# A change to a kernel

A Trainium2 kernel in raw Bass. Each change is traced through the code before it is run; then its result is given, and at the end why.

## The inputs

From the reference program:

~~~python
D_MODEL = 1024
BATCH = 1
SEQ = 512
DEPTH = 1
DEC_BATCH = 8
DEC_SEQ = 1
PAST_LEN = 2048
PAGE_SIZE = 128
MLA_HEADS = 8
MLA_NOPE = 64
MLA_ROPE = 32
MLA_V = 64
MLA_Q_RANK = 384
MLA_KV_RANK = 256
MLA_ROW = MLA_KV_RANK + MLA_ROPE
DSA_HEADS = 8
DSA_KV_HEADS = 2
DSA_HEAD_DIM = 64
DSA_GROUP = DSA_HEADS // DSA_KV_HEADS
IDX_HEADS = 8
IDX_DIM = 64
TOPK_MAX = 256
D_MIX = MLA_HEADS * MLA_V + DSA_HEADS * DSA_HEAD_DIM
N_BUCKETS = 32
MAX_DISTANCE = 128
ROPE_THETA = 10000.0
D_FF = ((8 * D_MODEL + 3 * 256 - 1) // (3 * 256)) * 256
Q_BLOCK = 128
EPS = 1e-6
IN_SPLITS = (MLA_Q_RANK, MLA_KV_RANK, MLA_ROPE,
             DSA_HEADS * DSA_HEAD_DIM, DSA_KV_HEADS * DSA_HEAD_DIM, DSA_KV_HEADS * DSA_HEAD_DIM,
             IDX_HEADS * IDX_DIM, IDX_DIM, IDX_HEADS)
D_IN = sum(IN_SPLITS)
MLA_SCALE = (MLA_NOPE + MLA_ROPE) ** -0.5
DSA_SCALE = DSA_HEAD_DIM ** -0.5
IDX_SCALE = (IDX_DIM * IDX_HEADS) ** -0.5
kernel_name = 'hymba_mla_dsa_adaln_decode_step'
~~~

The reference program's inputs, by name, type and shape:

~~~text
x_prompt: float32 [1, 512, 1024]
x_sample: float32 [8, 1, 1024]
c_prompt: float32 [1, 1024]
c_sample: float32 [8, 1024]
cache_mla: float32 [1, 160, 128, 288]
cache_kv: float32 [1, 160, 128, 2, 2, 64]
cache_idx: float32 [1, 160, 128, 64]
page_table: int32 [8, 16]
rel_bias: float32 [32, 8]
w_ada: float32 [1, 1024, 6144]
b_ada: float32 [1, 6144]
g_norm_mix: float32 [1, 1024]
g_norm_ffn: float32 [1, 1024]
w_in: float32 [1, 1024, 2024]
g_q_lat: float32 [1, 384]
w_uq: float32 [1, 384, 8, 96]
g_kv_lat: float32 [1, 256]
w_ukv: float32 [1, 256, 8, 128]
g_mla_q_nope: float32 [1, 64]
g_mla_q_rope: float32 [1, 32]
g_mla_k_nope: float32 [1, 64]
g_mla_k_rope: float32 [1, 32]
g_dsa_q: float32 [1, 64]
g_dsa_k: float32 [1, 64]
g_out: float32 [1, 1024]
w_out: float32 [1, 1024, 1024]
w_ffn_in: float32 [1, 1024, 5632]
w_ffn_out: float32 [1, 2816, 1024]
~~~

## The kernel

This version passes the check below. Parts that the changes do not touch are left out, as marked.

~~~python
from contextlib import ExitStack
import numpy as np
import concourse.bass as bass
from concourse import mybir
F32 = mybir.dt.float32
F32R = mybir.dt.float32r
I32 = mybir.dt.int32
ALU = mybir.AluOpType
ACT = mybir.ActivationFunctionType
AXX = mybir.AxisListType.X
RMAX = bass.bass_isa.ReduceOp.max
RADD = bass.bass_isa.ReduceOp.add
D, SEQ, NB, PAST, PAGE = 1024, 512, 8, 2048, 128
NPG = PAST // PAGE
H, NOPE, ROPE, VD = 8, 64, 32, 64
QK = NOPE + ROPE
QR, KVR = 384, 256
ROW = KVR + ROPE
HD, IDX = 64, 64
TOPK_P, TOPK_S = min(256, SEQ // 4), min(256, (PAST + 1) // 4)
# ... lines 21 to 23 left out
T = SEQ + NB
HT = T // 2
KD = D // 128
KF = DFF // 128
MLA_SCALE = float(QK) ** -0.5
DSA_SCALE = float(HD) ** -0.5
IDX_SCALE = float(IDX * 8) ** -0.5
NEG = -1e30
TAKEN = -3e38
C_KV, C_KR, C_Q, C_K, C_V, C_QI, C_KI, C_WI = 384, 640, 672, 1184, 1312, 1440, 1952, 2016
G_MIX, G_FFN, G_OUT, G_QL, G_KVL, G_Q, G_KN, G_KR, G_DQ, G_DK, N_GAIN = 0, 8, 16, 24, 27, 29, 30, 30, 31, 32, 33
# ... lines 35 to 63 left out
    near = bucket(255 - np.arange(384))
    far = bucket(PAST - np.arange(PAST + 1))
    onehot = (np.concatenate([near, far])[None, :] == np.arange(NBUCK)[:, None]).astype(f)
    cext = np.zeros((128, 512), f)
# ... lines 68 to 89 left out
def build(nc, a, o):
    U = units()
    stack = ExitStack()
    with stack as ctx:
        place = {}
        def sb(name, shape, dt=F32):
            place[name] = (nc.sbuf_base + 31) // 32 * 32
            return ctx.enter_context(nc.sbuf_tensor(name, shape, dt))
# ... lines 98 to 100 left out
        def sem(name):
            if name not in sems:
                sems[name] = ctx.enter_context(nc.semaphore(name))
            return sems[name]
# ... lines 105 to 107 left out
        r1 = sb("r1", [128, 8320])
        qiz = sb("qiz", [128, 8, T])
        wring = sb("wring", [128, 5632])
        latT = sb("latT", [128, 2, T])
        kT = sb("kT", [128, T])
        vT = sb("vT", [128, T])
# ... lines 114 to 116 left out
        msk = sb("msk", [128, 1152])
# ... lines 118 to 122 left out
        gT = sb("gT", [128, N_GAIN + 48])
        epsc = sb("epsc", [128, 1])
        cext = sb("cext", [128, 512])
        wtok = sb("wtok", [128, 5, 8])
        psA = ctx.enter_context(nc.psum_tensor("psA", [128, 2, 2, 512], F32))
        psV = ctx.enter_context(nc.psum_tensor("psV", [128, 2, 2, 512], F32))
        ident, flip, ones = mats[:, 0, :], mats[:, 1, :], mats[:, 2, :]
        block64, block96, rot96 = mats[:, 3, :], mats[0:QK, 4, 0:QK], mats[0:QK, 5, 0:QK]
        qcat, kcat, qz = wide[:, 0:8, :], wide[:, 8:16, :], wide[:, 16:24, :]
# ... lines 132 to 139 left out
        sqx = r1[:, 0:KD * T].rearrange("p (k t) -> p k t", k=KD)
        sq = r1[:, 0:4 * T].rearrange("p (k t) -> p k t", k=4)
        raw = r1[:, 4 * T:6 * T].rearrange("p (k t) -> p k t", k=2)
        sd = r1[:, 8 * T:10 * T].rearrange("p (k t) -> p k t", k=2)
# ... lines 144 to 148 left out
        grow = r1[:, 7824:7856]
        hsq = [wring[:, x * 768:(x + 1) * 768] for x in range(2)]
# ... lines 151 to 157 stand in the diff
        A_SS = nA; nA += 1
# ... lines 159 to 170 left out
        IQ = [(qt, h) for qt in range(1, 4) for h in range(H)]
        STEP = [("q", t) for t in range(5)] + [("k", t) for t in range(4)]
        V_H = nV; nV += len(STEP)
        A_IQ, A_B = [], []
# ... lines 175 to 180 left out
        V_BIAS = nV; nV += 3
# ... lines 182 to 190 left out
        AT = [(g, qt, h) for g in range(2) for qt in range(4) for h in range(H)]
        A_PT, V_S = nA, nV
# ... lines 193 to 196 left out
        A_KD, V_SD = nA, nV
        nA += 4 * NB; nV += 2
# ... lines 199 to 205 stand in the diff
        nA += PADA; nV += PADV
        A_G, V_U = nA, nV
# ... lines 208 to 213 left out
        sS = r1[:, 3072:4608].rearrange("p (s n) -> p s n", s=3)
        sP = r1[:, 4608:6144].rearrange("p (s n) -> p s n", s=3)
# ... lines 216 to 221 stand in the diff
        by_sample = lambda x: wring[:, x * 136:(x + 1) * 136].rearrange("p (b s) -> p b s", b=NB)
        sct, key_i, key_hi, key_lo, above, equal, before = (by_sample(x) for x in range(7))
        as_int = lambda w: w.bitcast(I32)
        thr, cand, step_up, counts, room = (wring[:, 952 + 8 * x:960 + 8 * x] for x in range(5))
# ... lines 226 to 231 stand in the diff
        w1 = r1[:, 7168:8320]
# ... lines 233 to 237 left out
        small = sb("small", [128, 64])
# ... lines 239 to 246 left out
        ukT = hflat[0:64, 0:2048].rearrange("p (k n) -> p k n", k=2)
# ... lines 248 to 253 stand in the diff
        kx = [psV[:, x, :, 0:260] for x in range(2)]
        lps = [psA[:, x, 0, :] for x in range(2)]
        krps, ropeps, latp = psA[:, 0, 1, :], psA[:, 1, 1, 0:128], psA[:, 1, 1, 0:256]
        sq2 = [wring[:, 3072 + x * 512:3584 + x * 512] for x in range(2)]
        krow, krT, ropeS = wflat[:, 11264:11776], wring[:, 4096:4608], wring[:, 4608:4736]
        heads = lambda w: w.rearrange("p (h d) -> p h d", h=H)
# ... lines 260 to 276 left out
        odT = wflat[:, 10752:10816].rearrange("p (b h) -> p b h", b=NB)
# ... lines 278 to 283 stand in the diff
        yt = hT[:].rearrange("p a t -> p (a t)")[:, 0:2048].rearrange("p (s n) -> p s n", s=2)
# ... lines 285 to 312 left out
        sa = lambda n: psA[:, n % 2]
        sv = lambda n: psV[:, n % 2]
# ... lines 315 to 337 stand in the diff
        lat_turned, lat_high, lat_split, kx_full, kx_squared, kx_dotted, page_sums, ss_ready = (sem(x) for x in (
# ... lines 339 to 352 stand in the diff
        down_w = [sem(f"down_w{s}") for s in range(4)]
        down_used, w_high, w_split, x_high, x_split, a_high, a_split = (sem(x) for x in ("down_used", "w_high", "w_split", "x_high", "x_split", "a_high", "a_split"))
        h_squared, h_summed, h_root, h_ready, tab_loaded, gback_set = (sem(x) for x in ("h_squared", "h_summed", "h_root", "h_ready", "tab_loaded", "gback_set"))
# ... lines 356 to 462 left out
        def sp_tail(sp):
            wo = a["w_out"][0].rearrange("(k p) n -> p k n", p=128)
            wf = a["w_ffn_in"][0].rearrange("(k p) n -> p k n", p=128)
# ... lines 466 to 472 stand in the diff
            load(3, wo, 3 * 128)
# ... lines 474 to 511 left out
        def pe_program(pe):
# ... lines 513 to 752 left out
            for u in range(-1, NA + 2):
# ... lines 754 to 759 left out
                if u % 2 == 1 and 0 < u < NA:
                    pe.wait_ge(cnt_ready, u // 2 + 1)
                    pe.matmul(totals[:, 0:8], ones, counts, start=True, stop=True, skip_group_check=True).then_inc(cnt_total, 1)
                if 1 <= u <= NA:
# ... lines 764 to 782 stand in the diff
            pe.matmul(totals[:, 8:16], ones, ends[:, 0:8], start=True, stop=True, skip_group_check=True)
            pe.matmul(totals[:, 16:24], earlier, ends[:, 8:16], start=True, stop=True, skip_group_check=True).then_inc(cnt_total, 1)
            pe_decode(pe)
            pe_tail(pe)
        def pe_decode(pe):
# ... lines 788 to 815 left out
            def rope_turn(b):
# ... lines 817 to 822 stand in the diff
            def rope_product(b):
                pe.wait_ge(kr_taken, b + 1)
                if b >= 2:
                    pe.wait_ge(lat_out, b - 1)
                for c in range(4):
                    mm = pe.matmul(ropeps[:, c * 32:(c + 1) * 32], krT[:, c * 128:(c + 1) * 128], qrope[:, b, :], start=True, stop=True,
                                   skip_group_check=True)
                mm.then_inc(rope_full, 1)
            def weigh(b):
                pe.wait_ge(pm_ready, b + 1)
                pe.wait_ge(rope_taken, min(b + 2, NB))
                for j in range(NPG + 1):
                    rows = pgs[:, b % 2, j, 0:KVR] if j < NPG else tok[:, 4, 0:KVR]
# ... lines 836 to 845 stand in the diff
                b, j = divmod(m, NPG)
# ... lines 847 to 851 left out
                if j == 3:
# ... lines 853 to 858 stand in the diff
            pe.wait_ge(lat_out, NB)
            for k in range(2):
                for b in range(NB):
                    c = k * 64 + b * 8
                    mm = pe.matmul(sa(n)[:, 0, c:c + 8], olb[:, b, k * 128:(k + 1) * 128], sel[:, 64:72], start=True, stop=True,
                                   skip_group_check=True)
# ... lines 865 to 867 left out
            for h in range(H):
                for k in range(2):
                    mm = pe.matmul(sv(V_OV)[(h % 2) * 64:(h % 2) * 64 + 64, 0, (h // 2) * 8:(h // 2) * 8 + 8],
                                   wukv[:, k, h * 128 + 64:(h + 1) * 128], olT[:, k, :].rearrange("p (b h) -> p h b", b=NB)[:, h, :],
                                   start=(k == 0), stop=(k == 1), skip_group_check=True)
# ... lines 873 to 879 stand in the diff
# ... lines 880 to 919 left out
            for t in range(NB):
# ... lines 921 to 927 left out
                pe.matmul(psV[0:8, par, 1, 0:128], ptb[0:NB, par, NPG, :], tok[0:NB, 4, 416:544], start=False, stop=True,
                          skip_group_check=True).then_inc(d_pv, 1)
# ... lines 930 to 932 left out
            for b in range(NB):
# ... lines 934 to 947 stand in the diff
# ... lines 948 to 962 left out
# ... lines 963 to 969 stand in the diff
# ... lines 970 to 1010 left out
        def act_program(act):
# ... lines 1012 to 1121 left out
            def put_back(x):
                what, t = STEP[x]
# ... lines 1124 to 1130 stand in the diff
                if x < len(STEP):
# ... lines 1132 to 1155 left out
            A(ssnew[:], ssnew[:], ACT.Sqrt, scale=1.0 / NOPE, bias=epsc[0:NB]).then_inc(ssn_root, 1)
            act.wait_ge(idx_acc, len(IQ))
# ... lines 1158 to 1163 stand in the diff
                    g, qt, h = AT[u]
                    W = (qt + 1) * 128
# ... lines 1166 to 1184 stand in the diff
            A = nc.scalar.activation
# ... lines 1186 to 1214 left out
            def exps(b):
                act.wait_ge(shifted, b + 1)
                A(pm[b % 2], pm[b % 2], ACT.Exp, scale=MLA_SCALE).then_inc(p_exp, 1)
# ... lines 1218 to 1225 stand in the diff
            for m in range(G):
                b, j = divmod(m, NPG)
# ... lines 1228 to 1230 left out
                if j == 1:
# ... lines 1232 to 1237 stand in the diff
                        if b + 1 < NB:
# ... lines 1239 to 1254 left out
            for x in range(3):
                act.wait_ge(a_full, A_PD + x + 1)
                dst, rows = (ptd[:, x * 8:x * 8 + 8, :].rearrange("p j r -> p (j r)"), 128) if x < 2 else (ptd[0:NB, 16, :], NB)
                A(dst, sa(A_PD + x)[0:rows, 0, 0:(512 if x < 2 else 64)], ACT.Identity).then_inc(a_free, 1)
            for t, b in enumerate(V_ORDER):
                act.wait_ge(d_pv, t + 1)
                A(od[:, b, :], psV[0:8, t % 2, 1, 0:128], ACT.Identity).then_inc(d_out, 1)
            act.wait_ge(a_full, A_OD + 1)
# ... lines 1263 to 1275 stand in the diff
            act.wait_ge(a_full, A_SS2 + 1)
            A(halves(sd[:, 0, :]), sa(A_SS2)[:, :, 0:HT], ACT.Sqrt, scale=1.0 / D, bias=epsc[:]).then_inc(a_free, 1)
# ... lines 1278 to 1294 left out
        def dve_program(v):
# ... lines 1296 to 1311 left out
            def win_low(n):
# ... lines 1313 to 1320 stand in the diff
                    ada_bias(c - 1)
# ... lines 1322 to 1434 left out
            v.wait_ge(idx_acc, len(IQ))
# ... lines 1436 to 1443 stand in the diff
                v.tensor_copy(toep[:, j * 1024:(j + 1) * 1024], sv(n).rearrange("p b n -> p (b n)")).then_inc(v_free, 1)
# ... lines 1445 to 1457 left out
            for p0, c in ((0, 0), (64, 8)):
                for odd in range(2):
                    v.tensor_copy(w1v[p0:p0 + 64, :, c + odd:c + 8:2],
                                  qiz[odd * 64:odd * 64 + 64, odd:8:2, SEQ:T].rearrange("p h b -> p b h")).then_inc(w1_ready, 1)
# ... lines 1462 to 1467 stand in the diff
            v.wait_ge(v_full, V_WC + 1)
# ... lines 1469 to 1492 left out
            v.wait_ge(a_free, A_AQ + 1)
# ... lines 1494 to 1499 stand in the diff
            v.tensor_scalar(small[:, 41:42], small[:, 8:9], 0.0, None, ALU.mult).then_inc(irel_ready, 1)
            v.wait_ge(v_full, V_ISW + 1)
            v.tensor_copy(sct[:, :, 0:NPG].rearrange("p b (x two) -> p x b two", two=2),
# ... lines 1503 to 1516 stand in the diff
                link(v.tensor_scalar(as_int(key_i), as_int(sct), 31, -2 ** 31, ALU.arith_shift_right, ALU.bitwise_or))
                link(v.tensor_tensor(as_int(key_i), as_int(sct), as_int(key_i), ALU.bitwise_xor))
                link(v.tensor_scalar(as_int(above), as_int(key_i), 16, 0xFFFF, ALU.arith_shift_right, ALU.bitwise_and))
# ... lines 1520 to 1526 stand in the diff
                    link(v.tensor_scalar(cand, thr, bit, None, ALU.add))
                    link(v.tensor_tensor(above, keys, over(cand), ALU.is_ge))
                    v.tensor_reduce(counts, above, AXX, ALU.add).then_inc(cnt_ready, 1)
                    yield
                    v.wait_ge(cnt_total, k + 1)
                    link(v.tensor_scalar(step_up, totals[:, 0:8], TOPK_S - 0.5, bit, ALU.is_gt, ALU.mult))
                    link(v.tensor_tensor(thr, thr, step_up, ALU.add))
                    if k == 15:
                        link(v.tensor_tensor(above, key_hi, over(thr), ALU.is_gt))
                        link(v.tensor_tensor(equal, key_hi, over(thr), ALU.is_equal))
                        link(v.scalar_tensor_tensor(key_lo, key_lo, 1.0, equal, ALU.add, ALU.mult))
                        link(v.scalar_tensor_tensor(key_lo, above, 65537.0, key_lo, ALU.mult, ALU.add))
                        link(v.tensor_scalar(key_lo, key_lo, -1.0, None, ALU.add))
                        link(v.memset(thr, 0.0))
                    yield
                link(v.tensor_tensor(above, key_lo, over(thr), ALU.is_gt))
                link(v.tensor_tensor(equal, key_lo, over(thr), ALU.is_equal))
                v.tensor_reduce(ends[:, 0:8], above, AXX, ALU.add)
                v.tensor_reduce(ends[:, 8:16], equal, AXX, ALU.add).then_inc(cnt_ready, 1)
                v.wait_ge(cnt_total, STEPS + 1)
                link(v.tensor_copy(room, totals[:, 8:16]))
                v.tensor_tensor(room, room, totals[:, 16:24], ALU.add).then_inc(totals_read, 1)
                v.wait_ge(totals_read, 1)
                link(v.memset(before[:, :, 0:1], 0.0))
                for s in range(NPG):
                    link(v.tensor_tensor(before[:, :, s + 1:s + 2], before[:, :, s:s + 1], equal[:, :, s:s + 1], ALU.add))
                link(v.tensor_scalar(room, room, -1.0, float(TOPK_S), ALU.mult, ALU.add))
                link(v.tensor_tensor(before, before, over(room), ALU.is_lt))
# ... lines 1555 to 1594 stand in the diff
            dve_tail(v, link)
        def dve_decode(v, link):
# ... lines 1597 to 1621 left out
            def shift(b):
                v.wait_ge(gmax, b + 1)
                v.tensor_tensor(pm[b % 2], sfull[b % 2], hstat[:, 1, :].unsqueeze(1).broadcast_to([128, NPG + 1, 8]), ALU.subtract).then_inc(shifted, 1)
# ... lines 1625 to 1635 stand in the diff
                ins = v.memset(sfull[x][:, NPG, :], NEG)
            ins.then_inc(neg_set, 1)
            low_part(0)
            for m in range(G):
# ... lines 1640 to 1646 left out
                if b >= 1:
# ... lines 1648 to 1653 stand in the diff
            v.tensor_copy(mixT[:, 0:4, SEQ:T], sv(V_OV)[:, 0, 0:32].rearrange("p (k b) -> p k b", k=4)).then_inc(v_free, 1)
# ... lines 1655 to 1664 left out
            for x in range(2):
                n = V_SD + x
                v.wait_ge(v_full, n + 1)
# ... lines 1668 to 1681 stand in the diff
            link(v.reciprocal(small[0:64, 12:13], small[0:64, 10:11]))
# ... lines 1683 to 1701 left out
        def split_input(v, n, k):
            v.tensor_copy(xhigh[:, k:k + 4, :], hT[:, k:k + 4, :]).then_inc(x_high, 1)
# ... lines 1704 to 1716 stand in the diff
# ... lines 1717 to 1786 left out
        def pool_program(g):
# ... lines 1788 to 1808 left out
            for b in range(NB):
                if b >= 2:
                    g.wait_ge(a_full, A_IP + 2 * b - 2)
# ... lines 1812 to 1823 stand in the diff
# ... lines 1824 to 1832 left out
            for b in range(NB):
# ... lines 1834 to 1837 left out
# ... lines 1838 to 1843 stand in the diff
            g.wait_ge(lat_pv, NB)
# ... lines 1845 to 1881 left out
~~~

## The check

Each version is built for the chip and then run in the instruction-level simulator with its race detector on. The run must end, and the outputs must be finite and agree with the reference within bounds. A version can fail by a data race, a semaphore race, a deadlock, NaN or inf, wrong values, a read of memory that it has not written, or a refusal by the build. The simulator fills memory that was never written with NaN and refuses most reads of bytes that still belong to an earlier tile.

## Change 1, to the kernel above

~~~diff
--- before.py
+++ after.py
@@ -151,7 +151,7 @@
         htm = [wring[:, 1536 + x * 768:2304 + x * 768] for x in range(3)]
         hss = [wring[:, 3840 + x * 16:3856 + x * 16] for x in range(2)]
         hrt = wring[:, 3872:4128].rearrange("p (h d) -> p h d", h=H)
-        gback = sb("gback", [128, 2])
+        gback = sb("gback", [128, 3])
         halves = lambda ap: ap.rearrange("p (h t) -> p h t", h=2)
         nA = 0
         A_XT = [nA + i for i in range(7)]; nA += 7
@@ -199,7 +199,7 @@
         V_SN = nV; nV += 1
         A_PD = nA; nA += 3
         A_OD = nA; nA += 1
-        A_MIX = nA; nA += 2
+        A_MIX = nA; nA += 1
         V_OUT = nV; nV += 8
         A_SS2 = nA; nA += 1
         PADA, PADV = nA % 2, nV % 2
@@ -216,6 +216,10 @@
         sPT = r1[:, 6144:7680].rearrange("p (s n) -> p s n", s=3)
         ohn, g8, rbias = r1[0:32, 3072:3456], r1[0:8, 3456:3840], r1[0:32, 3840:3848]
         stat = sb("stat", [128, 3, 4])
+        lsum = [vT[:, x * 8:x * 8 + 8] for x in range(2)]
+        rsum, ss8 = vT[:, 16:24], vT[:, 24:32]
+        dump = r1[:, 0:512]
+        comb = [wring[:, 4098 + x * 512:4610 + x * 512] for x in range(2)]
         gated = sb("gated", [128, 2, 8])
         top8 = sb("top8", [128, 8])
         trev, toep = wring[:, 0:2048], wring[:, 2050:4098]
@@ -226,6 +230,7 @@
         ends = wring[:, 992:1008]
         earlier = wring[:, 1008:1136]
         totals = psA[:, 0, 1, :]
+        ptot = [wring[:, 1136 + x * 8:1144 + x * 8] for x in range(2)]
         ip = r1[:, 3848:5896].rearrange("p (s n) -> p s n", s=2)
         kiT = r1[:, 0:1024].rearrange("p (s n) -> p s n", s=2)
         irel = r1[:, 6144:7168]
@@ -248,6 +253,7 @@
         aqraw = hflat[:, 2048:2176]
         ssnew = sb("ssnew", [NB, 8])
         qflat = qiz[:].rearrange("p a t -> p (a t)")
+        otm = [qflat[:, x * 512:(x + 1) * 512] for x in range(8)]
         bm64, s64, ohf = r1[0:64, 0:2049], r1[0:64, 2049:4098], r1[0:32, 2049:4098]
         qs8 = r1[0:NB, 3072:3840]
         pgs = wflat[:, 0:9216].rearrange("p (s j n) -> p s j n", s=2, j=NPG)
@@ -278,6 +284,8 @@
         mask_rows = nc.dram_tensor("mask_rows", [NB, PAST + 1], F32, kind="Internal").ap()
         toepv = toep.rearrange("p (h n) -> p h n", h=H)
         mixT = hT
+        sqs = r1[:, 0:64].rearrange("p (k b) -> p k b", k=8)
+        rms8 = r1[:, 64:80].rearrange("p (g b) -> p g b", g=2)
         bias_rows = nc.dram_tensor("bias_rows", [8, 384], F32, kind="Internal").ap()
         MQ = {1: (0, 256), 2: (256, 640), 3: (640, 1152)}
         actT = wide[:, 0:KF, :]
@@ -315,23 +323,23 @@
         a_full, a_free, v_full, v_free = sem("a_full"), sem("a_free"), sem("v_full"), sem("v_free")
         in_loaded, const_loaded, wres_loaded = sem("in_loaded"), sem("const_loaded"), sem("wres_loaded")
         gain_loaded, sel_loaded = sem("gain_loaded"), sem("sel_loaded")
-        ada_full, ada_part, ada_sum, ada_done, c_zeroed, ada_first = (sem(x) for x in ("ada_full", "ada_part", "ada_sum", "ada_done", "c_zeroed", "ada_first"))
+        ada_full, ada_part, ada_sum, ada_done, c_zeroed = (sem(x) for x in ("ada_full", "ada_part", "ada_sum", "ada_done", "c_zeroed"))
         ada_w = [sem(f"ada_w{s}") for s in range(8)]
         ada_at = [wring[:, 0:2048], wring[:, 2048:4096], wflat[:, 0:2048], wflat[:, 2048:4096], r1[:, 5200:7248],
                   wukv[:].rearrange("p k n -> p (k n)"), wflat[:, 5720:7768], tok[:].rearrange("p a n -> p (a n)")[:, 0:2048]]
         aslot = lambda c: ada_at[c if c < 8 else 6 + c % 2].rearrange("p (k n) -> p k n", k=KD)
         win_w = [sem(f"win_w{s}") for s in range(4)]
-        c_silu, eps_set, amod_done, hT_scaled, hT_done = sem("c_silu"), sem("eps_set"), sem("amod_done"), sem("hT_scaled"), sem("hT_done")
-        zeroed, norm_done, rope_done, dve_chain, act_chain = sem("zeroed"), sem("norm_done"), sem("rope_done"), sem("dve_chain"), sem("act_chain")
+        c_silu, eps_set, hT_scaled, hT_done = sem("c_silu"), sem("eps_set"), sem("hT_scaled"), sem("hT_done")
+        zeroed, norm_done, rope_done, dve_chain = sem("zeroed"), sem("norm_done"), sem("rope_done"), sem("dve_chain")
         kr_spread, tokens_stored = sem("kr_spread"), sem("tokens_stored")
         sq_written = sem("sq_written")
-        idx_acc, bias_loaded, bias_out, trev_loaded, toep_done = sem("idx_acc"), sem("bias_loaded"), sem("bias_out"), sem("trev_loaded"), sem("toep_done")
-        mask_done, stats_ready, exp_done, p_ready, pv_done, o_free = (sem(x) for x in ("mask_done", "stats_ready", "exp_done", "p_ready", "pv_done", "o_free"))
-        mixed, sq2_written, x_new, h2_scaled, h2_done = (sem(x) for x in ("mixed", "sq2_written", "x_new", "h2_scaled", "h2_done"))
+        idx_acc, bias_loaded, bias_out, trev_loaded = sem("idx_acc"), sem("bias_loaded"), sem("bias_out"), sem("trev_loaded")
+        stats_ready, exp_done, pv_done, o_free = (sem(x) for x in ("stats_ready", "exp_done", "pv_done", "o_free"))
+        sq2_written, x_new, h2_scaled, h2_done = (sem(x) for x in ("sq2_written", "x_new", "h2_scaled", "h2_done"))
         y_stored = [sem(f"y_stored{s}") for s in range(2)]
         ptab_loaded, qs_gained, w1_ready, irel_ready, wz_ready, pn_ready = (sem(x) for x in (
             "ptab_loaded", "qs_gained", "w1_ready", "irel_ready", "wz_ready", "pn_ready"))
-        far_loaded, mask_out, mask_back, top_done, bm_ready = (sem(x) for x in ("far_loaded", "mask_out", "mask_back", "top_done", "bm_ready"))
+        far_loaded, mask_out, mask_back, top_done = (sem(x) for x in ("far_loaded", "mask_out", "mask_back", "top_done"))
         idx_pages = [sem(f"idx_pages{x}") for x in range(2)]
         mla_pages = [sem(f"mla_pages{x}") for x in range(2)]
         kv_rows = [sem(f"kv_rows{x}") for x in range(3)]
@@ -339,14 +347,18 @@
             "lat_turned", "lat_high", "lat_split", "kx_full", "kx_squared", "kx_dotted", "page_sums", "ss_ready"))
         kr_packed, kr_turned, kr_taken, rope_full, rope_taken, rope_read = (sem(x) for x in (
             "kr_packed", "kr_turned", "kr_taken", "rope_full", "rope_taken", "rope_read"))
-        aq_rounded, aq_done, qrope_zero, qrope_done, tab_high, tab_done, tab_q, ssn_ready, ssn_root = (sem(x) for x in (
-            "aq_rounded", "aq_done", "qrope_zero", "qrope_done", "tab_high", "tab_done", "tab_q", "ssn_ready", "ssn_root"))
+        aq_done, qrope_zero, qrope_done, tab_high, tab_done, tab_q, ssn_ready, ssn_root = (sem(x) for x in (
+            "aq_done", "qrope_zero", "qrope_done", "tab_high", "tab_done", "tab_q", "ssn_ready", "ssn_root"))
         smax, gmax, shifted, p_exp, psum_ready, gsum, pm_ready = (sem(x) for x in ("smax", "gmax", "shifted", "p_exp", "psum_ready", "gsum", "pm_ready"))
         lat_pv, lat_out, s64_ready, p64_exp, p64_ready, ptb_ready, d_pv, d_out = (sem(x) for x in (
             "lat_pv", "lat_out", "s64_ready", "p64_exp", "p64_ready", "ptb_ready", "d_pv", "d_out"))
         rows_ready = sem("rows_ready")
         new_score, new_in, cnt_ready, cnt_total = (sem(x) for x in ("new_score", "new_in", "cnt_ready", "cnt_total"))
         totals_read = sem("totals_read")
+        mask_cut, comb_ready, o_scaled, o_squared = (sem(x) for x in (
+            "mask_cut", "comb_ready", "o_scaled", "o_squared"))
+        mix_root, mix_rec, mix_scaled, mix_turned, mix_taken, l_free = (sem(x) for x in (
+            "mix_root", "mix_rec", "mix_scaled", "mix_turned", "mix_taken", "l_free"))
         STEPS = 32
         mix_s, neg_set, new_sums = sem("mix_s"), sem("neg_set"), sem("new_sums")
         tail_w = [sem(f"tail_w{s}") for s in range(4)]
@@ -466,7 +478,7 @@
             wd = a["w_ffn_out"][0].rearrange("(k p) n -> p k n", p=128)
             def load(s, src, col):
                 sp.dma_start(pieces(wraw[s]), src[:, :, bass.ds(col, 128)]).then_inc(tail_w[s], 16)
-            sp.wait_ge(p_ready, len(AT))
+            sp.wait_ge(lat_pv, NB)
             for s in range(3):
                 load(s, wo, s * 128)
             sp.wait_ge(v_full, V_SD + 2)
@@ -764,19 +776,19 @@
                     g, qt, h = AT[u - 1]
                     n = A_PT + u - 1
                     pe.wait_ge(a_free, n - 1)
-                    pe.wait_ge(p_ready, u)
+                    pe.wait_ge(exp_done, u)
                     for kt in range(qt + 1):
                         mm = pe.transpose(sa(n)[:, 0, kt * 128:(kt + 1) * 128], sP[:, (u - 1) % 3, kt * 128:(kt + 1) * 128], ident)
                     mm.then_inc(a_full, 1)
                 if u >= 2:
                     g, qt, h = AT[u - 2]
-                    pair, p0 = (u - 2) // 2, (h % 2) * 64
+                    group = (u - 2) // 8
                     pe.wait_ge(a_free, A_PT + u - 1)
-                    if pair >= 2 and h % 2 == 0:
-                        pe.wait_ge(o_free, pair - 1)
+                    if group >= 2 and h == 0:
+                        pe.wait_ge(o_free, group - 1)
                     for kt in range(qt + 1):
                         vv = vm[:, kt, h * 64:(h + 1) * 64] if g == 0 else tok[:, kt, 416 + (h // 4) * 64:480 + (h // 4) * 64]
-                        mm = pe.matmul(psV[p0:p0 + 64, pair % 2, 1, 0:128], vv, sPT[:, (u - 2) % 3, kt * 128:(kt + 1) * 128],
+                        mm = pe.matmul(psV[:, group % 2, 1, h * 64:(h + 1) * 64], sPT[:, (u - 2) % 3, kt * 128:(kt + 1) * 128], vv,
                                        start=(kt == 0), stop=(kt == qt), skip_group_check=True)
                     mm.then_inc(pv_done, 1)
             pe.wait_ge(cnt_ready, STEPS + 1)
@@ -817,6 +829,7 @@
                 pe.wait_ge(kr_packed, b + 1)
                 if b >= 1:
                     pe.wait_ge(kr_taken, b)
+                    pe.wait_ge(mix_taken, min(2 * b, 8))
                 for c in range(4):
                     mm = pe.transpose(krps[:, c * 128:(c + 1) * 128], krow[:, c * 128:(c + 1) * 128], ident)
                 mm.then_inc(kr_turned, 1)
@@ -836,10 +849,18 @@
                     q = 32 * (j % 4)
                     mm = pe.matmul(latp[q:q + 32], pm32[b % 2][:, j, :], rows, start=(j < 4), stop=(j > NPG - 4), skip_group_check=True)
                 mm.then_inc(lat_pv, 1)
+            def mix_turn(x, b):
+                pe.wait_ge(mix_scaled, x + 1)
+                pe.wait_ge(kr_taken, b + 1)
+                if x >= 1:
+                    pe.wait_ge(mix_taken, x)
+                for c in range(4):
+                    mm = pe.transpose(krps[:, c * 128:(c + 1) * 128], otm[x][:, c * 128:(c + 1) * 128], ident)
+                mm.then_inc(mix_turned, 1)
             pe.wait_ge(totals_read, 1)
             pe.wait_ge(a_free, A_PT + len(AT))
             pe.wait_ge(v_free, V_S + len(AT))
-            pe.wait_ge(o_free, len(AT) // 2)
+            pe.wait_ge(o_free, len(AT) // 8)
             pe.wait_ge(qrope_done, 1)
             turn(0)
             for m in range(G):
@@ -853,6 +874,8 @@
                     rope_product(b)
                 if j == 7 and b >= 1:
                     weigh(b - 1)
+                if b < 4 and j in (9, 13):
+                    mix_turn(2 * b + j // 13, b)
             weigh(NB - 1)
             n = A_OL
             pe.wait_ge(a_free, n - 1)
@@ -873,7 +896,7 @@
             mm.then_inc(v_full, 1)
             pe.wait_ge(far_loaded, 16)
             pe.wait_ge(pn_ready, 2)
-            pe.wait_ge(o_free, len(AT) // 2)
+            pe.wait_ge(o_free, len(AT) // 8)
             for x in range(3):
                 n = V_BF + x
                 pe.wait_ge(v_free, n - 1)
@@ -934,14 +957,13 @@
                 mm = pe.transpose(sa(n)[:, 0, b * 8:b * 8 + 8], od[:, b, :], ident[0:8, 0:8])
             mm.then_inc(a_full, 1)
         def pe_tail(pe):
+            n = A_MIX
+            pe.wait_ge(sq2_written, 1)
+            pe.wait_ge(a_free, n - 1)
             for g in range(2):
-                n = A_MIX + g
-                pe.wait_ge(sq2_written, 4 * g + 4)
-                pe.wait_ge(a_free, n - 1)
-                for hf in range(2):
-                    for k in range(4):
-                        mm = pe.matmul(sa(n)[:, hf, 0:HT], ones, sqx[:, 4 * g + k, hf * HT:(hf + 1) * HT], start=(k == 0), stop=(k == 3))
-                mm.then_inc(a_full, 1)
+                for k in range(4):
+                    mm = pe.matmul(sa(n)[:, 0, g * 8:g * 8 + 8], ones, sqs[:, 4 * g + k, :], start=(k == 0), stop=(k == 3), skip_group_check=True)
+            mm.then_inc(a_full, 1)
             def passes(low, high, src, out, k0=0, nk=KD, last=KD, need=None):
                 for k in range(nk):
                     if need is not None and k % need[1] == 0:
@@ -963,7 +985,7 @@
             out_turn(1)
             n = A_SS2
             pe.wait_ge(a_free, n - 1)
-            pe.wait_ge(sq2_written, 16)
+            pe.wait_ge(sq2_written, 9)
             for hf in range(2):
                 for k in range(KD):
                     mm = pe.matmul(sa(n)[:, hf, 0:HT], ones, sqx[:, k, hf * HT:(hf + 1) * HT], start=(k == 0), stop=(k == KD - 1))
@@ -1124,7 +1146,7 @@
                 n, w, c = A_B[x], (128 if t < 4 else NB), t * 128
                 act.wait_ge(a_full, n + 1)
                 src = sa(n).rearrange("p b (h t) -> p (b h) t", h=4)
-                dst, d, g = (qcat, QK, 0) if what == "q" else (kcat, NOPE, 1)
+                dst, d, g = (qcat, QK, 2 if t < 4 else 0) if what == "q" else (kcat, NOPE, 1)
                 A(dst[0:d, :, c:c + w], src[0:d, :, 0:w], ACT.Identity, scale=gback[0:d, g:g + 1]).then_inc(a_free, 1)
             act.wait_ge(gback_set, 1)
             for x in range(len(STEP) + 2):
@@ -1158,6 +1180,9 @@
             for n in range(16):
                 act.wait_ge(a_full, A_IP + n + 1)
                 A(kiT[:, n % 2, :], sa(A_IP + n)[:, 0, :], ACT.Identity).then_inc(a_free, 1)
+            def square_mix(x):
+                act.wait_ge(o_scaled, x + 1)
+                A(dump, otm[x], ACT.Square, accum_out=ss8[:, x:x + 1]).then_inc(o_squared, 1)
             NA = len(AT)
             for u in range(NA + 2):
                 if u < NA:
@@ -1166,19 +1191,19 @@
                     act.wait_ge(stats_ready, u + 1)
                     if u >= 3:
                         act.wait_ge(a_full, A_PT + u - 2)
-                    A(sP[:, u % 3, 0:W], sS[:, u % 3, 0:W], ACT.Exp, scale=(MLA_SCALE if g == 0 else 1.0),
-                      bias=stat[:, u % 3, 1:2], accum_out=stat[:, u % 3, 2:3]).then_inc(exp_done, 1)
+                    if h == 0 and u >= 16:
+                        act.wait_ge(l_free, u // 8 - 1)
+                    A(sP[:, u % 3, 0:W], sS[:, u % 3, 0:W], ACT.Exp, scale=-1.0,
+                      bias=stat[:, u % 3, 0:1], accum_out=lsum[u // 8 % 2][:, h:h + 1]).then_inc(exp_done, 1)
                 if 1 <= u <= NA:
                     n, W = A_PT + u - 1, (AT[u - 1][1] + 1) * 128
                     act.wait_ge(a_full, n + 1)
                     if u - 1 >= 3:
                         act.wait_ge(pv_done, u - 3)
                     A(sPT[:, (u - 1) % 3, 0:W], sa(n)[:, 0, 0:W], ACT.Identity).then_inc(a_free, 1)
-                if u >= 3 and u % 2 == 1:
-                    g, qt, h = AT[u - 2]
-                    pair = (u - 2) // 2
-                    act.wait_ge(pv_done, u - 1)
-                    A(mixT[:, 4 * g + h // 2, qt * 128:(qt + 1) * 128], psV[:, pair % 2, 1, 0:128], ACT.Identity).then_inc(o_free, 1)
+                if u >= 12 and u % 8 == 4:
+                    square_mix(u // 8 - 1)
+            square_mix(7)
             act_decode(act)
             act_tail(act)
         def act_decode(act):
@@ -1218,8 +1243,12 @@
             def take(b):
                 act.wait_ge(lat_pv, b + 1)
                 A(olb[:, b, :], latp, ACT.Identity).then_inc(lat_out, 1)
+            def scale_mix(x):
+                A(otm[x], otm[x], ACT.Identity, scale=ss8[:, x:x + 1]).then_inc(mix_scaled, 1)
             act.wait_ge(aq_done, 1)
             act.wait_ge(pv_done, len(AT))
+            act.wait_ge(o_squared, 8)
+            A(ss8, ss8, ACT.Sqrt, scale=1.0 / 512, bias=epsc[:]).then_inc(mix_root, 1)
             query_columns(0)
             query_columns(1)
             rounded_up(0)
@@ -1232,6 +1261,10 @@
                     take_rope(b)
                 if j == 3:
                     take_rope_scores(b)
+                if b < 4 and j in (5, 9):
+                    if b == 0 and j == 5:
+                        act.wait_ge(mix_rec, 1)
+                    scale_mix(2 * b + j // 9)
                 if b >= 1:
                     if j == 0:
                         roots(b - 1)
@@ -1263,13 +1296,10 @@
             A(odT.rearrange("p b h -> p (b h)"), sa(A_OD)[:, 0, 0:64], ACT.Identity).then_inc(a_free, 1)
         def act_tail(act):
             A = nc.scalar.activation
-            act.wait_ge(o_free, len(AT) // 2)
             act.wait_ge(mix_s, 1)
-            for k in range(KD):
-                A(sqx[:, k, :], mixT[:, k, :], ACT.Square).then_inc(sq2_written, 1)
-            for g in range(2):
-                act.wait_ge(a_full, A_MIX + g + 1)
-                A(halves(sd[:, g, :]), sa(A_MIX + g)[:, :, 0:HT], ACT.Sqrt, scale=1.0 / 512, bias=epsc[:]).then_inc(a_free, 1)
+            A(sqs, mixT[:, :, SEQ:T], ACT.Square).then_inc(sq2_written, 1)
+            act.wait_ge(a_full, A_MIX + 1)
+            A(rms8, sa(A_MIX)[:, 0, 0:16].rearrange("p (g b) -> p g b", g=2), ACT.Sqrt, scale=1.0 / 512, bias=epsc[:]).then_inc(a_free, 1)
             act.wait_ge(x_new, 8)
             for k in range(KD):
                 A(sqx[:, k, :], xT[:, k, :], ACT.Square).then_inc(sq2_written, 1)
@@ -1313,8 +1343,11 @@
                 v.wait_ge(in_high, n + 1)
                 v.tensor_tensor(winlow[n % 4], winraw[n % 4], winhigh[n % 2].bitcast(F32), ALU.subtract).then_inc(in_split, 1)
             v.wait_ge(a_free, A_XT[6] + 1)
-            v.tensor_copy(gback[0:64, 0:1], gT[0:64, G_Q:G_Q + 1])
-            v.tensor_copy(gback[0:64, 1:2], gT[0:64, G_KN:G_KN + 1]).then_inc(gback_set, 1)
+            v.tensor_copy(gback[0:64, 1:2], gT[0:64, G_KN:G_KN + 1])
+            link(v.tensor_copy(gback[0:64, 0:1], gT[0:64, G_Q:G_Q + 1]))
+            v.tensor_scalar(gT[:, G_DQ:G_DQ + 1], gT[:, G_DQ:G_DQ + 1], -DSA_SCALE, None, ALU.mult)
+            v.tensor_scalar(gback[:, 2:3], gback[:, 0:1], -MLA_SCALE, None, ALU.mult).then_inc(gback_set, 1)
+            v.wait_ge(gback_set, 1)
             for c in range(8):
                 ada_sums(c)
                 if c >= 1:
@@ -1436,8 +1469,23 @@
             for qt in range(1, 4):
                 m1 = MQ[qt][1]
                 link(v.tensor_tensor(msk[:, m1 - 128:m1], msk[:, m1 - 128:m1], cext[:, 384:512], ALU.add))
+            link(v.tensor_scalar(cext[:], cext[:], -1.0, None, ALU.mult))
+            def top_rounds():
+                for qt in range(1, 4):
+                    m0, m1 = MQ[qt]
+                    for r in range(TOPK_P // 8):
+                        link(v.max(top8[:], msk[:, m0:m1]))
+                        link(v.match_replace(msk[:, m0:m1], top8[:], msk[:, m0:m1], TAKEN))
+                        yield
+                    v.tensor_scalar(msk[:, m0:m1], msk[:, m0:m1], TAKEN / 2, -NEG, ALU.is_gt, ALU.mult).then_inc(mask_cut, 1)
+            rounds = top_rounds()
+            def some_rounds(n):
+                for _ in range(n):
+                    next(rounds, None)
+            some_rounds(3)
             v.wait_ge(v_full, V_BIAS + 1)
-            v.tensor_copy(g8, sv(V_BIAS)[0:8, 0, 0:384]).then_inc(v_free, 1)
+            v.tensor_scalar(g8, sv(V_BIAS)[0:8, 0, 0:384], -1.0, None, ALU.mult).then_inc(v_free, 1)
+            some_rounds(6)
             for j in range(2):
                 n = V_BIAS + 1 + j
                 v.wait_ge(v_full, n + 1)
@@ -1462,6 +1510,7 @@
             link(v.tensor_copy(qd[:].rearrange("p (b h) -> p b h", b=NB), qz[:, :, SEQ:T].rearrange("p h b -> p b h")))
             link(v.memset(qdz[:], 0.0))
             v.tensor_copy(qdz[:].rearrange("p (b x) -> p b x", x=72)[:, :, 0:8], qd[:].rearrange("p (b h) -> p b h", b=NB)).then_inc(w1_ready, 1)
+            some_rounds(5)
             v.wait_ge(v_full, V_KN + 1)
             v.tensor_copy(knew, sv(V_KN)[0:NB, 0, :]).then_inc(v_free, 1)
             v.wait_ge(const_loaded, 64)
@@ -1494,6 +1543,7 @@
             v.tensor_tensor(aq[:, 1], aqraw, aq[:, 0].bitcast(F32), ALU.subtract).then_inc(aq_done, 1)
             link(v.tensor_copy(rb64[:].rearrange("p (b h) -> p b h", b=NB), rbias.unsqueeze(1).broadcast_to([NBUCK, NB, 8])))
             v.tensor_scalar(small[:, 40:41], small[:, 8:9], 0.0, None, ALU.mult).then_inc(pn_ready, 1)
+            some_rounds(12)
             v.wait_ge(v_full, V_IS + 1)
             v.tensor_scalar(irel, sv(V_IS).rearrange("p b n -> p (b n)"), 0.0, None, ALU.max).then_inc(v_free, 1)
             v.wait_ge(v_free, V_IS + 1)
@@ -1503,14 +1553,6 @@
                           sv(V_ISW)[:, 0, 0:128].rearrange("p (x b two) -> p x b two", x=8, two=2)).then_inc(v_free, 1)
             v.wait_ge(v_free, V_ISW + 1)
             v.wait_ge(new_in, 16)
-            def top_rounds():
-                for qt in range(1, 4):
-                    m0, m1 = MQ[qt]
-                    for r in range(TOPK_P // 8):
-                        link(v.max(top8[:], msk[:, m0:m1]))
-                        link(v.match_replace(msk[:, m0:m1], top8[:], msk[:, m0:m1], TAKEN))
-                        yield
-                    link(v.tensor_scalar(msk[:, m0:m1], msk[:, m0:m1], TAKEN / 2, NEG, ALU.is_gt, ALU.mult))
             over = lambda w: w.unsqueeze(2).broadcast_to([128, NB, NPG + 1])
             def search():
                 link(v.tensor_scalar(sct, sct, 0.0, None, ALU.add))
@@ -1520,7 +1562,7 @@
                 link(v.tensor_scalar(as_int(equal), as_int(key_i), 0xFFFF, None, ALU.bitwise_and))
                 link(v.tensor_copy(key_hi, as_int(above)))
                 link(v.tensor_copy(key_lo, as_int(equal)))
-                link(v.tensor_scalar(earlier, cext[:, 384:512], -1.0, None, ALU.is_lt))
+                link(v.tensor_scalar(earlier, cext[:, 384:512], 1.0, None, ALU.is_gt))
                 link(v.memset(thr, 0.0))
                 for k in range(STEPS):
                     keys, bit = (key_hi, key_lo)[k // 16], float(2 ** (15 - k % 16))
@@ -1555,40 +1597,34 @@
                 link(v.tensor_tensor(before, before, equal, ALU.mult))
                 link(v.tensor_tensor(before, before, above, ALU.add))
                 v.tensor_scalar(sct, before, 0.5, NEG, ALU.is_lt, ALU.mult).then_inc(top_done, 1)
-            rounds, steps = top_rounds(), search()
+            steps = search()
+            def take_group(x):
+                v.wait_ge(exp_done, 8 * x + 8)
+                link(v.reciprocal(rsum, lsum[x % 2]))
+                v.wait_ge(pv_done, 8 * x + 8)
+                v.tensor_tensor(heads(otm[x]), heads(psV[:, x % 2, 1, :]), rsum.unsqueeze(2).broadcast_to([128, H, 64]), ALU.mult).then_inc(o_free, 1)
+                v.wait_ge(o_free, x + 1)
+                v.tensor_scalar(rsum, rsum, 1.0, None, ALU.mult).then_inc(o_scaled, 1)
             NA = len(AT)
-            for u in range(NA + 1):
-                if u < NA:
-                    g, qt, h = AT[u]
-                    n, W, c = V_S + u, (qt + 1) * 128, u % 3
-                    S = sS[:, c, 0:W]
-                    v.wait_ge(v_full, n + 1)
-                    if u >= 3:
-                        v.wait_ge(exp_done, u - 2)
-                    if g == 0:
-                        v.tensor_tensor_reduce(S, sv(n)[:, 0, 0:W], cext[:, 512 - W:512], 1.0, TAKEN, ALU.add, ALU.max,
-                                               stat[:, c, 0:1]).then_inc(v_free, 1)
-                        v.wait_ge(v_free, n + 1)
-                        v.tensor_scalar(stat[:, c, 1:2], stat[:, c, 0:1], -MLA_SCALE, None, ALU.mult).then_inc(stats_ready, 1)
-                    else:
-                        near = min(W, 256)
-                        if W > near:
-                            link(v.tensor_scalar(S[:, 0:W - near], sv(n)[:, 0, 0:W - near], DSA_SCALE, toepv[:, h, 0:1], ALU.mult, ALU.add))
-                        v.scalar_tensor_tensor(S[:, W - near:W], sv(n)[:, 0, W - near:W], DSA_SCALE, toepv[:, h, 256 - near:256],
-                                               ALU.mult, ALU.add).then_inc(v_free, 1)
-                        v.wait_ge(v_free, n + 1)
-                        mask = cext[:, 384:512] if qt == 0 else msk[:, MQ[qt][0]:MQ[qt][1]]
-                        link(v.tensor_tensor_reduce(S, S, mask, 1.0, TAKEN, ALU.add, ALU.max, stat[:, c, 0:1]))
-                        v.tensor_scalar(stat[:, c, 1:2], stat[:, c, 0:1], -1.0, None, ALU.mult).then_inc(stats_ready, 1)
-                if u >= 1:
-                    c, W = (u - 1) % 3, (AT[u - 1][1] + 1) * 128
-                    v.wait_ge(exp_done, u)
-                    link(v.reciprocal(stat[:, c, 3:4], stat[:, c, 2:3]))
-                    v.tensor_scalar(sP[:, c, 0:W], sP[:, c, 0:W], stat[:, c, 3:4], None, ALU.mult).then_inc(p_ready, 1)
-                for _ in range(2 if u % 2 or u == 0 else 1):
-                    next(rounds, None)
-                if u < NA:
-                    next(steps)
+            for u in range(NA):
+                g, qt, h = AT[u]
+                n, W, c = V_S + u, (qt + 1) * 128, u % 3
+                v.wait_ge(v_full, n + 1)
+                if u >= 3:
+                    v.wait_ge(exp_done, u - 2)
+                if g == 0:
+                    bias = cext[:, 512 - W:512]
+                else:
+                    v.wait_ge(comb_ready, u - NA // 2 + 1)
+                    bias = comb[u % 2][:, 0:W]
+                v.tensor_tensor_reduce(sS[:, c, 0:W], sv(n)[:, 0, 0:W], bias, 1.0, -TAKEN, ALU.add, ALU.min, stat[:, c, 0:1]).then_inc(v_free, 1)
+                v.wait_ge(v_free, n + 1)
+                v.tensor_scalar(stat[:, c, 1:2], stat[:, c, 0:1], 1.0, None, ALU.mult).then_inc(stats_ready, 1)
+                next(rounds, None)
+                if u >= 12 and u % 8 == 3:
+                    take_group(u // 8 - 1)
+                next(steps)
+            take_group(7)
             for _ in steps:
                 pass
             dve_decode(v, link)
@@ -1625,11 +1661,18 @@
             def row_sums(b):
                 v.wait_ge(p_exp, b + 1)
                 v.tensor_reduce(hstat[:, 2, :], pm[b % 2].rearrange("p j h -> p h j"), AXX, ALU.add).then_inc(psum_ready, 1)
+            def mix_take(x):
+                g, qt = divmod(x, 4)
+                v.wait_ge(mix_turned, x + 1)
+                v.tensor_tensor(mixT[:, 4 * g:4 * g + 4, qt * 128:(qt + 1) * 128], krps.rearrange("p (k n) -> p k n", k=4),
+                                gT[:, G_OUT + 4 * g:G_OUT + 4 * g + 4].unsqueeze(2).broadcast_to([128, 4, 128]), ALU.mult).then_inc(mix_taken, 1)
             def normalise(b):
                 v.wait_ge(gsum, b + 1)
                 link(v.reciprocal(hstat[:, 3, :], hstat[:, 3, :]))
                 v.tensor_tensor(pm[b % 2], pm[b % 2], hstat[:, 3, :].unsqueeze(1).broadcast_to([128, NPG + 1, 8]), ALU.mult).then_inc(pm_ready, 1)
             v.wait_ge(pv_done, len(AT))
+            v.wait_ge(mix_root, 1)
+            v.reciprocal(ss8, ss8).then_inc(mix_rec, 1)
             table(0)
             for x in range(2):
                 v.memset(pm32[x][:, :, 8:32], 0.0)
@@ -1648,6 +1691,8 @@
                     for at_j, step in ((1, scores), (3, shift), (4, row_sums), (5, normalise)):
                         if j == at_j:
                             step(b - 1)
+                if b < 4 and j in (10, 14):
+                    mix_take(2 * b + j // 14)
             for step in (scores, shift, row_sums, normalise):
                 step(NB - 1)
             v.wait_ge(v_full, V_OV + 1)
@@ -1668,14 +1713,14 @@
                 for g in range(2):
                     c4 = 2 * x + g
                     ins = v.scalar_tensor_tensor(s64[:, c4 * 512:(c4 + 1) * 512].rearrange("r (j p) -> r j p", j=4),
-                                                 sv(n)[0:64, g, :].rearrange("r (j p) -> r j p", j=4), DSA_SCALE,
+                                                 sv(n)[0:64, g, :].rearrange("r (j p) -> r j p", j=4), -1.0,
                                                  by_slot[:, 4 * c4:4 * c4 + 4, :], ALU.mult, ALU.add)
                 ins.then_inc(v_free, 1)
             v.wait_ge(v_full, V_SN + 1)
             v.tensor_tensor_reduce(small[0:64, 0:8], sv(V_SN)[0:64, 0, 0:8], sel[0:64, 72:80], 1.0, 0.0, ALU.mult, ALU.add,
                                    small[0:64, 8:9]).then_inc(v_free, 1)
             v.wait_ge(v_free, V_SN + 1)
-            link(v.scalar_tensor_tensor(s64[:, PAST:PAST + 1], small[0:64, 8:9], DSA_SCALE, bm64[:, PAST:PAST + 1], ALU.mult, ALU.add))
+            link(v.scalar_tensor_tensor(s64[:, PAST:PAST + 1], small[0:64, 8:9], -1.0, bm64[:, PAST:PAST + 1], ALU.mult, ALU.add))
             link(v.tensor_reduce(small[0:64, 11:12], s64, AXX, ALU.max))
             v.tensor_scalar(small[0:64, 9:10], small[0:64, 11:12], -1.0, None, ALU.mult).then_inc(s64_ready, 1)
             v.wait_ge(p64_exp, 1)
@@ -1704,13 +1749,13 @@
             v.wait_ge(x_high, n + 1)
             v.tensor_tensor(xlow[:, k:k + 4, :], hT[:, k:k + 4, :], xhigh[:, k:k + 4, :].bitcast(F32), ALU.subtract).then_inc(x_split, 1)
         def dve_tail(v, link):
+            v.wait_ge(a_free, A_MIX + 1)
+            link(v.reciprocal(rms8, rms8))
+            hs = mixT[:, :, SEQ:T]
+            link(v.tensor_tensor(hs.rearrange("p (g k) b -> p g k b", g=2), hs.rearrange("p (g k) b -> p g k b", g=2),
+                                 rms8.unsqueeze(2).broadcast_to([128, 2, 4, NB]), ALU.mult))
+            link(v.tensor_tensor(hs, hs, gT[:, G_OUT:G_OUT + 8].unsqueeze(2).broadcast_to([128, 8, NB]), ALU.mult))
             for g in range(2):
-                v.wait_ge(a_free, A_MIX + g + 1)
-                link(v.reciprocal(sd[:, g, :], sd[:, g, :]))
-                for k in range(4 * g, 4 * g + 4):
-                    v.scalar_tensor_tensor(mixT[:, k, :], mixT[:, k, :], gT[:, G_OUT + k:G_OUT + k + 1], sd[:, g, :],
-                                           ALU.mult, ALU.mult).then_inc(mixed, 1)
-                v.wait_ge(mixed, 4 * g + 4)
                 split_input(v, g, 4 * g)
             def add_gated(slot, m, gate, count, s):
                 x = xT[:, bass.ds(m, 1), :].rearrange("p a t -> p (a t)")
@@ -1812,12 +1857,25 @@
                 fetch(ip[:, b % 2, :], "cache_idx", IDX, b, idx_pages[b % 2])
             mla_rows = lambda b: fetch(pgs[:, b % 2].rearrange("p j n -> p (j n)"), "cache_mla", ROW, b, mla_pages[b % 2])
             kv_rows_of = lambda b, s: fetch(kvp[s].rearrange("p j n -> p (j n)"), "cache_kv", 256, b, kv_rows[s])
-            g.wait_ge(v_full, V_S + len(AT) // 2)
+            def combine(x):
+                _, qt, h = AT[len(AT) // 2 + x]
+                W = (qt + 1) * 128
+                near = min(W, 256)
+                c = comb[x % 2]
+                if h == 0 and qt >= 1:
+                    g.wait_ge(mask_cut, qt)
+                if x >= 2:
+                    g.wait_ge(stats_ready, len(AT) // 2 + x - 1)
+                mask = cext[:, 384:512] if qt == 0 else msk[:, MQ[qt][0]:MQ[qt][1]]
+                if W > near:
+                    g.tensor_scalar(c[:, 0:W - near], mask[:, 0:W - near], toepv[:, h, 0:1], None, ALU.add)
+                g.tensor_tensor(c[:, W - near:W], mask[:, W - near:W], toepv[:, h, 256 - near:256], ALU.add).then_inc(comb_ready, 1)
+            g.wait_ge(v_full, V_S + len(AT) // 2 + 1)
             mla_rows(0)
+            for x in range(len(AT) // 2):
+                combine(x)
             g.wait_ge(v_full, V_S + len(AT))
             mla_rows(1)
-            g.wait_ge(pv_done, len(AT))
-            kv_rows_of(0, 0)
             def head_max(b):
                 g.wait_ge(smax, b + 1)
                 g.partition_all_reduce(hstat[:, 1, :], hstat[:, 0, :], 128, RMAX).then_inc(gmax, 1)
@@ -1838,6 +1896,9 @@
                 if 1 <= b + 1 < NB - 1:
                     g.wait_ge(lat_pv, b + 1)
                     mla_rows(b + 2)
+                if b == 4:
+                    g.wait_ge(mix_turned, 8)
+                    kv_rows_of(0, 0)
                 if b == NB - 2:
                     g.wait_ge(lat_pv, b + 1)
                     kv_rows_of(1, 1)
~~~

### Trace

1. Hunks in order.
- `gback` grows to `[128, 3]`; `A_MIX` takes one number instead of two.
- New views: `lsum`, `rsum`, `ss8` in `vT[:, 0:32]`; `dump` in `r1[:, 0:512]`; `comb` in `wring[:, 4098:5122]`; `ptot` in `wring`; `otm` in `qiz`; `sqs`, `rms8` in `r1[:, 0:80]`.
- Semaphores: `p_ready`, `mixed`, `ada_first` and others go; `mask_cut`, `comb_ready`, `o_scaled`, `o_squared`, `mix_*`, `l_free` come.
- SP tail: first weight load waits `lat_pv` instead of `p_ready`.
- PE: transposes wait `exp_done`; PV puts 8 heads into one bank, gated by `o_free`; `mix_turn` is added in decode; the tail sums only 16 columns.
- ACT: `put_back` takes gain column 2; exps use scale -1.0 and accumulate into `lsum`; `square_mix`, `scale_mix` are added; the tail shrinks.
- DVE: gains scaled, `cext` and `g8` negated, `top_rounds` moved forward, main loop rewritten with `take_group`; `mix_take`, new tail.
- Pool: `combine` builds the bias tiles; `kv_rows_of(0, 0)` moves to b == 4.

2. Signs. Prefill q carries -MLA_SCALE or -DSA_SCALE, `cext` and `g8` are negated, and the kept mask value is 0 against `-NEG` = 1e30. `tensor_tensor_reduce(..., -TAKEN, ALU.add, ALU.min, ...)` yields the minimum of the negated scores. Exp with `scale=-1.0, bias=stat[:, u % 3, 0:1]` gives exp(score - max). Decode DSA q shares the `G_DQ` column, and `-1.0` replaces `DSA_SCALE` there; decode MLA q (t = 4) keeps column 0. These agree.

3. Does ACT read `gback` column 2 before it is written? The copy of column 0 is linked, the scaling carries `.then_inc(gback_set, 1)`, and ACT has `act.wait_ge(gback_set, 1)`. Ordered. The initial fill of rows 64 and up is in left-out lines.

4. Top-k rounds. `TOPK_P` = min(256, 128) = 128, so 16 rounds per qt and 48 yields; the 49th `next` performs the third cut. Before the loop 3 + 6 + 5 + 12 = 26 are spent, so the third cut falls at u = 22. `mask_cut` reaches 3 before DVE first needs `comb_ready` at u = 32. No cycle here.

5. The `comb` ring. `combine(x)` for x >= 2 waits `stats_ready` at 32 + x - 1; the previous reader of that slot is u = 32 + x - 2, whose `stats_ready` count is exactly that. DVE waits `comb_ready` at u - 31 and reads `comb[u % 2]`, the same parity. Pool starts after `v_full` reaches V_S + 33, and its operands are all SBUF, legal for GpSimd. This closes.

6. The main loop, group by group. There are NA = 64 entries, 8 per group, so groups 0 to 7. Which groups does DVE take? The line is `if u >= 12 and u % 8 == 3:` with `take_group(u // 8 - 1)`.
- u = 3: below 12, skipped.
- u = 11: 11 % 8 = 3 and 11 // 8 - 1 = 0, but 11 >= 12 is false. Skipped.
- u = 19: `take_group(1)`.
- u = 27, 35, 43, 51, 59: groups 2, 3, 4, 5, 6.
- after the loop: `take_group(7)`.
Group 0 is never taken. The calls number seven, not eight.

7. What depends on group 0? ACT has `if u >= 12 and u % 8 == 4: square_mix(u // 8 - 1)`. At u = 12 this is `square_mix(0)`, with `act.wait_ge(o_scaled, 1)`. The only increment of `o_scaled` is the last line of `take_group`, first called at DVE u = 19. ACT has issued the exp for u = 12 by then, so `exp_done` stops at 13.

8. Can DVE reach u = 19? At u it waits `v.wait_ge(exp_done, u - 2)`. u = 15 needs 13 and gets through; u = 16 needs 14. ACT gives the 14th only at its u = 13, after `square_mix(0)`. DVE waits for ACT's exp and ACT waits for DVE's `o_scaled`. The cycle is closed. PE adds no increment to either semaphore.

9. Would the wait inside the function hold even without that cycle? `take_group(1)` increments `o_free` once and then has `v.wait_ge(o_free, x + 1)` = 2. With group 0 missing the count is 1, and DVE is the only engine that increments `o_free` after the ACT evacuation was removed. DVE would stop on itself. PE's `pe.wait_ge(o_free, len(AT) // 8)` wants 8 against seven calls at most.

10. The `lsum` reuse. ACT has `if h == 0 and u >= 16: act.wait_ge(l_free, u // 8 - 1)`, so at u = 16 it wants 1. `l_free` is a new name, and the printed lines increment it nowhere: `take_group` increments `o_free` and `o_scaled`, not `l_free`. Left-out lines stand unchanged and the old semaphore lists do not define it. ACT would stop at u = 16 even if group 0 were taken.

11. Remaining places, briefly. `dump` lies under `bm64` (`r1[0:64, 0:2049]`), and `square_mix(7)` is ordered after `o_scaled` but not visibly before the mask's return; the lines that load `bm64` are left out, and execution does not get that far. The PV bank holds eight `start` groups in disjoint columns, each group finished before the next begins; the Trainium skill's PSUM page says `first_mm` clears bits and not data, so finished heads survive. `sq2_written` now totals 1 + 8 = 9, matching PE's wait. `mix_turn` and `mix_take` pair over `krps` through `mix_taken`: at b = 1 `rope_turn` wants 2, and two were taken at b = 0.

12. Weighing. The first stop is certain on every schedule: ACT at u = 12 on `o_scaled`, DVE at u = 16 on `exp_done`, both from the missed u = 11. The unsignalled `l_free` is a second certain stop at u = 16. The possible `dump` overlap lies beyond both. The forecast is that the run does not end.

Verdict before the run: it deadlocks (chance of passing: 2 in 100).

### Result

The version deadlocked.

~~~text
DeadlockException: Deadlock detected!
simulate(): machine quiescent with 29 timeline(s) still parked — deadlock:
  core 0 I-11797: parked on SemWait { wait: SyncWait { sync_type: semaphore, id: 102, ant_name: Some("v_full"), wait_mode: sem_ge_imm, wait_value: Some(51), wait_reg: None }, receive_overhead_ns: 8 }
  core 0 I-220: parked on SemWait { wait: SyncWait { sync_type: semaphore, id: 160, ant_name: Some("top_done"), wait_mode: sem_ge_imm, wait_value: Some(1), wait_reg: None }, receive_overhead_ns: 0 }
  core 0 I-2260: parked on SemWait { wait: SyncWait { sync_type: semaphore, id: 142, ant_name: Some("exp_done"), wait_mode: sem_ge_imm, wait_value: Some(14), wait_reg: None }, receive_overhead_ns: 29 }
  core 0 I-7752: parked on SemWait { wait: SyncWait { sync_type: semaphore, id: 213, ant_name: Some("o_scaled"), wait_mode: sem_ge_imm, wait_value: Some(1), wait_reg: None }, receive_overhead_ns: 8 }
[cut]
~~~

## Trying a fix

Steps 6 to 8 found the stop: `take_group(0)` is skipped at u = 11, so ACT parks on `o_scaled` 1 and DVE on `exp_done` 14. Step 10's unsignalled `l_free` would park ACT next. Step 11's `dump` under `bm64` likely lacks an order, so `top_done` also waits `o_squared`.

~~~diff
--- before.py
+++ after.py
@@ -1597,9 +1597,11 @@
                 link(v.tensor_tensor(before, before, equal, ALU.mult))
                 link(v.tensor_tensor(before, before, above, ALU.add))
+                v.wait_ge(o_squared, 8)
                 v.tensor_scalar(sct, before, 0.5, NEG, ALU.is_lt, ALU.mult).then_inc(top_done, 1)
             steps = search()
             def take_group(x):
                 v.wait_ge(exp_done, 8 * x + 8)
-                link(v.reciprocal(rsum, lsum[x % 2]))
+                v.reciprocal(rsum, lsum[x % 2]).then_inc(l_free, 1)
+                v.wait_ge(l_free, x + 1)
                 v.wait_ge(pv_done, 8 * x + 8)
                 v.tensor_tensor(heads(otm[x]), heads(psV[:, x % 2, 1, :]), rsum.unsqueeze(2).broadcast_to([128, H, 64]), ALU.mult).then_inc(o_free, 1)
@@ -1622,5 +1624,5 @@
                 v.tensor_scalar(stat[:, c, 1:2], stat[:, c, 0:1], 1.0, None, ALU.mult).then_inc(stats_ready, 1)
                 next(rounds, None)
-                if u >= 12 and u % 8 == 3:
+                if u >= 11 and u % 8 == 3:
                     take_group(u // 8 - 1)
                 next(steps)
~~~

With u = 11 admitted, eight groups are taken, and `o_free` and `o_scaled` reach 8. `l_free` rises once per reciprocal, before ACT's waits for 1 to 6. The wait on `o_squared` closes no cycle, since `o_scaled` 8 comes before it. The main risk is a hidden fault in the reused memory of `vT`, `qiz` and `wring`, or in decode, where earlier uses and loads stand in left-out lines. A pass is more likely than not. Chance of passing: 66 in 100.

The patched version passed the check.

The run confirms that eight takes and a signalled `l_free` let the program end with accepted values; the patched version was not run on a chip. The added wait on `o_squared`, a guess at left-out lines, gives up the overlap of `square_mix(7)` with the mask's last step, and no run shows that it was needed. The try's "DVE on `exp_done` 14" is false. PE stops on that count at its u = 14. DVE stops no later than its u = 15, where `next(steps)` waits for `cnt_total` 8, a count that PE gives only at its own u = 15.

## Why change 1 failed

An increment must be reachable while its waiter is parked. Here DVE's take of group 0 must stand at a trip that DVE can reach while ACT waits in its first square, and each newly awaited semaphore needs an increment, which `l_free` lacked. Before the change ACT evacuated PV itself, with no such wait. A chip would hang too; the Trainium skill's page on debugging hangs lists unsatisfiable semaphore waits as a usual cause.

The trace in hindsight. The forecast before the run was right, and steps 6 and 7 decided it. Steps 8 and 12 are false where they stop DVE at u = 16 on `exp_done`. PE waits for `exp_done` 14 at its u = 14 and stops there, so it never issues the count matmul of u = 15 and `cnt_total` stays at 7. DVE's sixteenth `next(steps)`, at u = 15, waits for `cnt_total` 8, so DVE does not reach u = 16. The cycle runs from ACT's wait on `o_scaled` to DVE, from DVE to PE through `cnt_total`, and from PE back to ACT through `exp_done`.

Steps 9 and 10 named further stops that the failing run does not reach. The patched version has neither: all eight groups are taken and the reciprocal signals `l_free`.

Step 11 left `dump` under `bm64` open because of left-out lines. The failing run does not test it. The patched version keeps that view but puts a wait on `o_squared` before `top_done`, so its pass does not tell whether the order was already there. Step 3 rested on left-out lines for the fill of `gback` rows 64 and up.

To carry over. When work per group moves into a software-pipelined loop, list the trips at which the producer's guard and the consumer's guard fire, the first group included, and find a reachable increment for each newly awaited semaphore.
